# A change to a kernel

A Trainium2 kernel in raw Bass. Each change is traced through the code before it is run; then its result is given, and at the end why.

## The inputs

From the reference program:

~~~python
D_MODEL = 1024
BATCH = 1
SEQ = 512
DEPTH = 2
DEC_BATCH = 8
DEC_SEQ = 8
PAST_LEN = 2048
PAGE_SIZE = 128
HEAD_DIM = 64
MIX_WIDTH = 3 * D_MODEL // 4
MEM_WIDTH = D_MODEL - MIX_WIDTH
MEM_HEADS = MEM_WIDTH // HEAD_DIM
N_MEM = 256
N_HEADS = MIX_WIDTH // HEAD_DIM
KV_HEADS = 4
GROUP = N_HEADS // KV_HEADS
KV_WIDTH = KV_HEADS * HEAD_DIM
CONV_WIDTH = 3
CMP_BLOCK = 32
CMP_STRIDE = 16
SEL_BLOCK = 64
N_SEL = 16
WINDOW = 512
ROT_DIM = HEAD_DIM // 4
ROPE_THETA = 500000.0
NORM_EPS = 1e-6
FORCE_BONUS = 1e4
Q_BLOCK = 64
N_CONV_LAYERS = (DEPTH + 1) // 2
N_NSA_LAYERS = DEPTH // 2
CONV_SPLITS = (MEM_WIDTH, MEM_WIDTH, MIX_WIDTH, MIX_WIDTH, MIX_WIDTH, MIX_WIDTH)
NSA_SPLITS = (MEM_WIDTH, MEM_WIDTH, MIX_WIDTH) + (KV_WIDTH,) * 6 + (3 * N_HEADS, MIX_WIDTH)
CONV_IN = sum(CONV_SPLITS)
NSA_IN = sum(NSA_SPLITS)
kernel_name = 'hybrid_shortconv_nsa_memory_decoder_step'
_drawn_inputs = setup_inputs
def setup_inputs(seed: int = 0) -> dict:
    key = jax.random.key(seed)
    ks = jax.random.split(key, 24)
    f32 = jnp.float32
    n_pages = PAST_LEN // PAGE_SIZE
    n_used = DEC_BATCH * n_pages
    n_pool = n_used + max(1, n_used // 4)
    w_keep = min(WINDOW, PAST_LEN)
    def nrm(k, shape, s=1.0):
        return s * jax.random.normal(k, shape, f32)
    page_table = jax.random.permutation(ks[6], n_pool)[:n_used].reshape(DEC_BATCH, n_pages).astype(jnp.int32)
    return {
        'x_prompt': nrm(ks[0], (BATCH, SEQ, D_MODEL)),
        'x_sample': nrm(ks[1], (DEC_BATCH, DEC_SEQ, D_MODEL)),
        'mem_prompt': nrm(ks[2], (BATCH, N_MEM, D_MODEL)),
        'cache_mem_kv': nrm(ks[3], (DEPTH, DEC_BATCH, N_MEM, 2, MEM_HEADS, HEAD_DIM)),
        'cache_cmp_kv': nrm(ks[4], (N_NSA_LAYERS, n_pool, PAGE_SIZE, 2, KV_HEADS, HEAD_DIM)),
        'cache_sel_kv': nrm(ks[5], (N_NSA_LAYERS, n_pool, PAGE_SIZE, 2, KV_HEADS, HEAD_DIM)),
        'page_table': page_table,
        'state_conv': nrm(ks[7], (N_CONV_LAYERS, DEC_BATCH, CONV_WIDTH - 1, MIX_WIDTH)),
        'state_win_kv': nrm(ks[8], (N_NSA_LAYERS, DEC_BATCH, w_keep, 2, KV_HEADS, HEAD_DIM)),
        'norm_g': 1.0 + nrm(ks[9], (DEPTH, D_MODEL), 0.1),
        'final_norm_g': 1.0 + nrm(ks[10], (D_MODEL,), 0.1),
        'mem_norm_g': 1.0 + nrm(ks[11], (DEPTH, D_MODEL), 0.1),
        'w_mem_kv': nrm(ks[12], (DEPTH, D_MODEL, 2 * MEM_WIDTH), D_MODEL ** -0.5),
        'w_in_conv': nrm(ks[13], (N_CONV_LAYERS, D_MODEL, CONV_IN), D_MODEL ** -0.5),
        'conv_w': nrm(ks[14], (N_CONV_LAYERS, CONV_WIDTH, MIX_WIDTH), CONV_WIDTH ** -0.5),
        'w_in_nsa': nrm(ks[15], (N_NSA_LAYERS, D_MODEL, NSA_IN), D_MODEL ** -0.5),
        'cmp_pos_w': (CMP_BLOCK ** -0.5) * (1.0 + nrm(ks[16], (N_NSA_LAYERS, 2, CMP_BLOCK, HEAD_DIM), 0.2)),
        'cmp_phi': nrm(ks[17], (N_NSA_LAYERS, 2, HEAD_DIM, HEAD_DIM), HEAD_DIM ** -0.5),
        'w_out': nrm(ks[18], (DEPTH, D_MODEL, D_MODEL), D_MODEL ** -0.5),
    }
def setup_inputs(seed=0):
    import zlib
    import numpy as np
    out = dict(_drawn_inputs(seed))
    spreads = {}
    factors = {'cache_sel_kv': 4.319}
    for name, (base, spread) in spreads.items():
        noise = np.random.default_rng([zlib.crc32(name.encode()), seed]).standard_normal(out[name].shape)
        drawn = base * np.exp(spread * noise) if base else spread * noise
        out[name] = jnp.asarray(drawn.astype(out[name].dtype))
    for name, factor in factors.items():
        out[name] = (out[name] * factor).astype(out[name].dtype)
    return out
~~~

## The kernel

This version passes the check below. Parts that the changes do not touch are left out, as marked.

~~~python
from contextlib import ExitStack
import numpy as np
import concourse.bass as bass
from concourse import mybir
F32 = mybir.dt.float32
I32 = mybir.dt.int32
ALU = mybir.AluOpType
ACT = mybir.ActivationFunctionType
AX = mybir.AxisListType.X
D = 1024
KD = D // 128
SEQ = 512
NB, NT = 8, 8
NS = NB * NT
PT = SEQ // 128
# ... lines 16 to 69 left out
for _n, _w in [("ident", 128), ("causal", 128), ("cmp_add", 128), ("cmp_mul", 128), ("same_gt", 128),
# ... lines 71 to 95 left out
        NSA_WORK += [(_n, "gate", b, [(0, 1), (2, 3), (4, 5), (0, 1)][b - 4]) for b in range(4, 8)]
    else:
        NSA_WORK += [(_n, "full", t, (t,)) for t in range(TT)]
C0_BLOCKS = 4
SILUS = 8
MEM_TURNS = [("k", 0), ("k", 1), ("p", 0), ("p", 1), ("k", 2), ("k", 3), ("p", 2), ("p", 3), ("k", 4), ("k", 5),
             ("p", 4), ("p", 5), ("s", 0), ("p", 6), ("p", 7), ("k", 6), ("k", 7), ("s", 1), ("s", 2), ("s", 3)]
def mem_taker(kind, i):
    return "A" if kind == "k" or i % 2 else "D"
# ... lines 105 to 110 stand in the diff
    def value(self, each, plus, base=0):
        rest = base + each * self.n + plus
        if isinstance(self.i, int):
            return self.i * self.per * each + rest
        assert rest > 0
        return self.i * (self.per * each) + rest
    def at(self, stride, plus=0):
        return self.i * (self.per * stride) + (self.n * stride + plus)
class Links:
# ... lines 120 to 126 left out
    def link(self, ins):
        self.did(ins)
        self.settle()
# ... lines 130 to 134 left out
def build(nc, I, O):
    ctx = ExitStack()
    with ctx:
# ... lines 138 to 141 left out
        PS = ctx.enter_context(nc.psum_tensor("PS", [128, 8, 512], F32))
        gates_dram = nc.dram_tensor("gates_scratch", [NS, 36], F32, kind="Internal").ap()
# ... lines 144 to 176 left out
        P1.append(at(20992, 1280).rearrange("p (t c) -> p t c", t=TT))
# ... lines 178 to 194 left out
        QT = at(26112, 3072).rearrange("p (r g c) -> p r g c", r=3, g=2)
# ... lines 196 to 213 left out
        SP = [at(2560 * n, 2560) for n in range(3)]
        PT_ = [at(13312 + 2560 * n, 2560) for n in range(2)]
        FUT = at(7680, 512)
        CSP = at(12288, 512)
        CPT = at(12800, 512)
# ... lines 219 to 300 left out
        pa_s, pa_m, pa_p, pa_n, pa_t, pa_ca, pa_cd, pa_v, pa_mix = [
            sem("pa_" + n) for n in ("scored", "max", "probs", "normed", "p_turned", "copied_act", "copied_dve",
                                     "values", "mixed")]
        pc_s, pc_m, pc_p, pc_n, pc_t, pc_c = [
            sem("pc_" + n) for n in ("scored", "shifted", "probs", "normed", "p_turned", "copied")]
# ... lines 306 to 341 left out
            return 2 * (x % 2) + gg
        def p_blocks(b):
            if b < 2:
                return [(b, ti, 0, 128 * ti) for ti in range(PT)]
            if b < 4:
                return [(b - 2, ti, 1, 128 * (ti - 1)) for ti in range(1, PT)] + [(b - 2, 3, 3, 384)]
            return [(gg, ti, 2, 256 * gg + 128 * (ti - 2)) for gg in range(2) for ti in (2, 3)]
        def p_column(gg, j):
# ... lines 350 to 356 stand in the diff
        def mem_turn(kind, i):
            return MEM_TURNS.index((kind, i))
        def mem_bank(kind, i):
            return 4 + mem_turn(kind, i) % 2
        def mem_took(l, n):
            who = mem_taker(*MEM_TURNS[n])
            each = [mem_taker(*w) for w in MEM_TURNS]
            return mt_a if who == "A" else mt_d, l * each.count(who) + each[:n + 1].count(who)
# ... lines 365 to 393 left out
        def _(sp):
# ... lines 395 to 502 left out
            sp.wait_ge(pa_t, BANKS_OF_P * (UNITS - 2))
            quad_load(sp, 0, 2, range(2), sa_lo)
            sp.wait_ge(pa_t, BANKS_OF_P * (UNITS - 1))
            quad_load(sp, 0, 3, range(2), sa_lo)
            sp.wait_ge(pa_s, PT * UNITS)
# ... lines 508 to 537 left out
        def _(pool):
# ... lines 539 to 607 left out
            pool.wait_ge(pa_t, BANKS_OF_P * (UNITS - 2))
            quad_load(pool, 0, 2, range(2, 4), sa_hi)
            pool.wait_ge(pa_t, BANKS_OF_P * (UNITS - 1))
# ... lines 611 to 621 left out
        def _(act):
# ... lines 623 to 650 left out
            for l in range(2):
                for m in range(2):
                    act.wait_ge(product, 2 * l + m + 1)
                    nc.scalar.copy(MKV[l][:, m, :], PS[:, 2 * l + m, :]).then_inc(kv_taken, 1)
            for l in range(2):
                act.wait_ge(kt_turned, l + 1)
                nc.scalar.copy(KTm[l].rearrange("p g m -> p (g m)"), PS[:, 4 + l, :]).then_inc(kt_taken, 1)
# ... lines 658 to 668 left out
            def copy_rows(b):
                for r in range(2):
                    act.wait_ge(cp_sum, 2 * b + r + 1)
                    nc.scalar.copy(CR[r], PS[:, 6 + r, :]).then_inc(cp_rows, 1)
# ... lines 673 to 676 left out
            def keep_blocks(b):
                act.wait_ge(cp_phi, b + 1)
                nc.scalar.copy(KC[:, :, b, 0:NC], PS[:, 7, 0:256].rearrange("p (g n) -> p g n", g=2)[:, :, 0:NC])
                nc.scalar.copy(VC[0:NC, b, :], PS[0:NC, 7, 256:512]).then_inc(cp_took, 1)
            for c in range(CT):
# ... lines 682 to 691 left out
                nc.scalar.copy(Cb[:, 384:576], PS[:, 4, 0:192]).then_inc(c_copied, 1)
# ... lines 693 to 707 left out
            def mem_act(l):
# ... lines 709 to 714 left out
                def exps(n):
                    T, pr = l * PT + n, n % 2
                    act.wait_ge(ma_m, 2 * (T + 1))
                    if n >= 2:
                        act.wait_ge(ma_t, 2 * (T - 1))
                    for h in range(4):
                        nc.scalar.activation(Pm[pr][:, h, :], PS[:, 2 * pr + h % 2, 256 * (h // 2):256 * (h // 2) + 256],
                                             ACT.Exp, bias=rs(60 + 8 * pr + h, 61 + 8 * pr + h),
                                             accum_out=rs(76 + 8 * pr + h, 77 + 8 * pr + h)).then_inc(ma_p, 1)
                def keys(b):
# ... lines 725 to 727 left out
                    nc.scalar.copy(KTb[l][b % 4].rearrange("p g m -> p (g m)"), PS[:, mem_bank("k", b), :]).then_inc(mt_a, 1)
                def probs(i):
                    n, g = i // 2, i % 2
                    act.wait_ge(ma_t, 2 * PT * l + i + 1)
                    nc.scalar.copy(PTm[l][g][:, :, 128 * n:128 * n + 128],
# ... lines 733 to 742 left out
                def sample_probs(p):
# ... lines 744 to 746 left out
                    nc.scalar.copy(SPTm[l][p % 2], PS[:, mem_bank("s", p), :]).then_inc(mt_a, 1)
                exps(0)
                keys(0)
                keys(1)
                exps(1)
# ... lines 752 to 754 left out
                exps(2)
                sample_exps(0)
                probs(3)
                exps(3)
# ... lines 759 to 781 left out
            for e, (n, kind, i, banks) in enumerate(NSA_WORK):
                c = CHUNK_ORDER[n]
                act.wait_ge(product, PBASE[B_N] + e + 1)
                if kind == "gate":
# ... lines 786 to 789 left out
                elif kind == "half":
                    if i < PT:
                        ins = nc.scalar.copy(P1[c][:, i, :], PS[:, i, 0:256])
                    else:
                        nc.scalar.copy(P1[c][0:NS, i, 0:128], PS[0:NS, i, 0:128])
                        ins = nc.scalar.copy(P1[c][0:NS, i, 128:256], PS[NS:128, i, 0:128])
                elif i < PT:
                    ins = nc.scalar.copy(P1[c][:, i, :], PS[:, i, :])
                else:
                    nc.scalar.copy(P1[c][0:NS, i, 0:256], PS[0:NS, i, 0:256])
                    ins = nc.scalar.copy(P1[c][0:NS, i, 256:512], PS[NS:128, i, 0:256])
# ... lines 801 to 815 left out
            for j in range(10):
                act.wait_ge(r_turned, j + 1)
                if j < 6:
                    nc.scalar.activation(QT[:, j // 2, j % 2, :], PS[:, j % 4, :], ACT.Copy, scale=-SCALE).then_inc(r_took, 1)
                else:
                    K = (KTs, KTw)[(j - 6) // 2]
                    nc.scalar.copy(K[:, j % 2, :], PS[:, j % 4, :]).then_inc(r_took, 1)
            act.wait_ge(cp_sum, PAGE_TILES // 2 + PT)
            nc.scalar.copy(CRp[0:NCP, :], PS[0:NCP, 2, :]).then_inc(cp_rows, 1)
            act.wait_ge(cp_turned, NB + 1)
            nc.scalar.copy(BLp[:, :, 0:NCP], PS[:, 3, :].rearrange("p (s c) -> p s c", s=4)[:, :, 0:NCP]
# ... lines 827 to 829 left out
            for gg in range(2):
                nc.scalar.copy(KCp[64 * gg:64 * gg + 64, :, 32 * gg:32 * gg + NCP],
                               PS[64 * gg:64 * gg + 64, 5, 0:256].rearrange("p (g n) -> p g n", g=2)[:, :, 0:NCP])
            for h in range(KVH):
                ins = nc.scalar.copy(VCp[32 * h:32 * h + NCP, h // 2, 64 * (h % 2):64 * (h % 2) + 64],
                                     PS[0:NCP, 5, 256 + 64 * h:320 + 64 * h])
            ins.then_inc(cp_took, 1)
            def cmp_exps(r):
                act.wait_ge(pc_m, r + 1)
                nc.scalar.activation(CSP, CSP, ACT.Exp, scale=-1.0).then_inc(pc_p, 1)
            def cmp_copy(r):
# ... lines 841 to 847 stand in the diff
                ti = KEY_TILES[0][i]
                nk, o = 128 * (ti + 1), KEY_TILES[1][ti]
                act.wait_ge(pa_m, 4 * u + i + 1)
                for gg in range(2):
                    S = SP[u % 3][:, 1280 * gg + o:1280 * gg + o + nk]
                    c = 4 * gg + ti
                    ins = nc.scalar.activation(S, S, ACT.Exp, bias=unit_stats(u, "max")[:, c:c + 1], scale=-1.0,
                                               accum_out=unit_stats(u, "sum")[:, c:c + 1])
                ins.then_inc(pa_p, 1)
            def copies(u, b):
                g = BANKS_OF_P * u + b
# ... lines 859 to 877 stand in the diff
                    cmp_exps(u // 4 + 1)
                if u % 4 == 3 and u // 4 < 2:
                    cmp_copy(u // 4 + 1)
            def front(t, prev):
                def took(first, last):
                    for j in range(first, last):
                        act.wait_ge(sa_ft, t.value(10, j + 1, base=START.sa_ft))
                        if j < 8:
                            nc.scalar.copy(skv(t.at(1), j // 2)[:, 2 * (j % 2):2 * (j % 2) + 2, 0:256],
                                           PS[:, 6 + j % 2, :].rearrange("p (q c) -> p q c", q=2)).then_inc(sa_fa, 1)
                        else:
                            nc.scalar.copy(SWKT[:, j - 8, :], PS[:, 6 + j % 2, :]).then_inc(sa_fa, 1)
# ... lines 890 to 913 left out
            def back(t, fronts):
                for j in range(0, 6, 2):
                    act.wait_ge(sa_bt, t.value(6, j + 1, base=START.sa_bt))
                    act.wait_ge(sa_used, t.value(6, j - 1, base=START.sa_used))
                    nc.scalar.copy(SPT[0], PS[:, 6, :].rearrange("p (s c) -> p s c", s=4)).then_inc(sa_ba, 1)
# ... lines 919 to 925 left out
        def _(pe):
            def mm(out, lhsT, rhs, start=True, stop=True):
                return nc.tensor.matmul(out, lhsT, rhs, start=start, stop=stop, skip_group_check=True)
            def turn(out, in_):
                return nc.tensor.transpose(out, in_, ident[0:in_.shape[0], 0:in_.shape[0]])
            pe.wait_ge(const_in, 48)
            def norm_turns(first, count):
                for j in range(first, first + count):
                    pe.wait_ge(scaled, j + 1)
                    for half in range(2):
# ... lines 936 to 938 left out
                        for k in range(4):
                            ins = turn(PS[:, n % 4, 128 * k:128 * k + 128],
# ... lines 941 to 944 left out
            for l in range(2):
                pe.wait_ge(w_in[l], 16)
                for m in range(2):
                    for k in range(KD):
                        ins = mm(PS[:, 2 * l + m, :], memT[l][:, k, 128 * m:128 * m + 128], W[l][:, k, :],
                                 k == 0, k == KD - 1)
                    ins.then_inc(product, 1)
            for l in range(2):
                pe.wait_ge(kv_taken, 2 * (l + 1))
                for g in range(2):
                    for m in range(2):
                        ins = turn(PS[:, 4 + l, 256 * g + 128 * m:256 * g + 128 * m + 128],
                                   MKV[l][:, m, 128 * g:128 * g + 128])
                ins.then_inc(kt_turned, 1)
            def chunk(src, Wb, taken, beside=None):
                for t in range(TT):
                    if taken is not None:
                        pe.wait_ge(*taken(t))
                    for k in range(KD):
                        if t < PT:
                            ins = mm(PS[:, t, :], src[:, k, 128 * t:128 * t + 128], Wb[:, k, :], k == 0, k == KD - 1)
                        else:
                            for h in range(2):
                                ins = mm(PS[64 * h:64 * h + 64, t, 0:256], src[:, k, SEQ:SEQ + NS],
# ... lines 969 to 976 left out
            for i in range(C0_BLOCKS):
                for k in range(KD):
                    mm(PS[:, 2 * i, 0:384], W[0][:, k, 128 * i:128 * i + 128], HT[:, k, 0:384], k == 0, k == KD - 1)
                    ins = mm(PS[:, 2 * i + 1, 0:192], W[0][:, k, 128 * i:128 * i + 128], HT[:, k, 384:576], k == 0,
# ... lines 981 to 983 left out
            def sums(A, Bp, p, tiles, per, name, out):
                n, o = per * tiles, per * (tiles - 1 - p)
                mm(out, C(name)[:, o:o + n], A, p == 0, False)
                mm(out, C(name)[:, o + 1:o + 1 + n], Bp, False, p == tiles - 1).then_inc(cp_sum, 1)
            def turn_blocks(rows, bank, nch):
                for s in range(4):
                    ins = turn(PS[:, bank, 128 * s:128 * s + nch], rows[0:nch, 128 * s:128 * s + 128])
                ins.then_inc(cp_turned, 1)
            def phi(BL, bank, nch):
                for g in range(2):
                    mm(PS[:, bank, 128 * g:128 * g + nch], S("phi_k"), BL[:, g, 0:nch])
                for g in range(2):
                    ins = mm(PS[0:nch, bank, 256 + 128 * g:384 + 128 * g], BL[:, 2 + g, 0:nch], S("phi_v"))
                ins.then_inc(cp_phi, 1)
            def page_sums(T):
# ... lines 999 to 1006 left out
                for tp in range(2):
                    for m in range(2):
                        p = 64 * tp + 32 * m
                        ins = mm(PS[p:p + 32, 6 + r, :], C("chunk4")[:, o:o + 32], rows_of(T - 1 + tp)[m])
# ... lines 1011 to 1047 left out
            def mem_pe(l):
# ... lines 1049 to 1052 left out
                def scores(n):
                    T, pr = l * PT + n, n % 2
                    if n >= 2:
                        pe.wait_ge(ma_p, 4 * (T - 1))
                    for h in range(4):
                        o = 64 * (h % 2)
                        ins = mm(PS[:, 2 * pr + h % 2, 256 * (h // 2):256 * (h // 2) + 256],
                                 MQT[l][o:o + 64, h // 2, 128 * n:128 * n + 128], KTm[l][o:o + 64, h // 2, :])
                    ins.then_inc(ma_s, 1)
# ... lines 1062 to 1070 left out
                def values(g):
                    pe.wait_ge(*mem_took(l, mem_turn("p", 6 + g)))
                    if g == 0:
                        pe.wait_ge(ma_p, 4 * PT * (l + 1))
                    for m in range(2):
                        for hh in range(2):
                            h = 256 + 128 * g + 64 * hh
                            ins = mm(PS[64 * hh:64 * hh + 64, g, :], MKV[l][:, m, h:h + 64], PTm[l][g][:, 2 * hh + m, :],
                                     m == 0, m == 1)
                    ins.then_inc(ma_o, 1)
# ... lines 1081 to 1101 left out
                def sample_turns(p):
                    pe.wait_ge(ms_p, NB // 2 * l + p + 1)
                    bank_free("s", p)
                    for i in range(2):
                        for m in range(2):
                            c = 128 * (2 * i + m)
                            ins = turn(PS[:, mem_bank("s", p), c:c + 128], SPs[l][(2 * p + i) % 4][:, 128 * m:128 * m + 128])
                    ins.then_inc(ms_t, 1)
                def sample_values(p):
# ... lines 1111 to 1113 left out
                    for i in range(2):
                        b = 2 * p + i
                        pe.wait_ge(ms_vin[b % 4], 32 * l + 16 * (b // 4 + 1))
                        for m in range(2):
                            for h in range(4):
                                c = 128 * (2 * i + m) + 32 * h
                                ins = mm(PS[32 * h:32 * h + 32, 2, 64 * b:64 * b + 64], SPTm[l][p % 2][:, c:c + 32],
                                         MCv[b % 4][:, m, 64 * h:64 * h + 64], m == 0, m == 1)
                    ins.then_inc(ms_o, 1)
                scores(0)
                scores(1)
# ... lines 1125 to 1128 left out
                scores(2)
# ... lines 1130 to 1134 left out
                scores(3)
# ... lines 1136 to 1146 left out
                values(0)
                values(1)
# ... lines 1149 to 1157 left out
                for b in range(NB):
                    ins = turn(PS[0:HD, 4 + b // 4, 128 * (b % 4):128 * (b % 4) + 128], SOm[l][:, b, :])
# ... lines 1160 to 1180 left out
            for e, (n, kind, i, banks) in enumerate(NSA_WORK):
# ... lines 1182 to 1189 left out
                for k in range(KD):
                    first, last = k == 0, k == KD - 1
                    if kind == "gate":
                        o = 128 * i if CHUNK_ORDER[n] == 0 else 256 + 128 * (i - 2) if i < 4 else 128 * (i - 4)
                        mm(PS[:, banks[0], 0:384], W[w][:, k, o:o + 128], HT[:, k, 0:384], first, last)
                        ins = mm(PS[:, banks[1], 0:192], W[w][:, k, o:o + 128], HT[:, k, 384:576], first, last)
                    else:
                        wide = 512 if kind == "full" else 256
                        if i < PT:
                            ins = mm(PS[:, i, 0:wide], HT[:, k, 128 * i:128 * i + 128], W[w][:, k, 0:wide], first, last)
                        else:
                            for h in range(2):
                                ins = mm(PS[64 * h:64 * h + 64, i, 0:wide // 2], HT[:, k, SEQ:SEQ + NS],
# ... lines 1203 to 1206 left out
            for j in range(TT):
                for k in range(KD):
                    ins = mm(PS[:, 5, 36 * j:36 * j + 36], HT[:, k, 128 * j:128 * j + 128], Wg[:, k, :], k == 0, k == KD - 1)
# ... lines 1210 to 1216 left out
            for j in range(10):
                if j >= 4:
                    pe.wait_ge(r_took, j - 3)
                for t in range(PT):
# ... lines 1221 to 1225 left out
                    ins = turn(PS[:, j % 4, 128 * t:128 * t + 128], src)
                ins.then_inc(r_turned, 1)
            for j in range(6):
                r, g = j // 2, j % 2
                src = P1[1 + r // 2][0:NS, PT, 256 * (r % 2) + 128 * g:256 * (r % 2) + 128 * g + 128]
                ins = turn(PS[:, 6, 64 * j:64 * j + 64], src)
            ins.then_inc(r_turned, 1)
            for j in range(4):
                src = P1[3 + j // 2][0:NS, PT, 256 + 128 * (j % 2):384 + 128 * (j % 2)]
                ins = turn(PS[:, 7, 64 * j:64 * j + 64], src)
            ins.then_inc(r_turned, 1)
            pe.wait_ge(r_took, 10)
            for p in range(PT):
                pe.wait_ge(cp_ra, NB * NTL + p + 1)
                pe.wait_ge(cp_rb, NB * NTL + p + 1)
                sums(PA[p % 2], PB[p % 2], p, PT, 8, "chunk", PS[0:8 * PT, 2, :])
            pe.wait_ge(cp_rows, 2 * NB + 1)
            turn_blocks(CRp, 3, NCP)
# ... lines 1244 to 1261 stand in the diff
                    return
                r, gp, s = unit(u)
                x, ti = 4 * u + i, KEY_TILES[0][i]
                nk = 128 * (ti + 1)
                if x >= 2:
                    pe.wait_ge(pa_m, x - 1)
                for gg in range(2):
                    o = 64 * gg
                    ins = mm(PS[:, score_bank(x, gg), 0:nk], QT[o:o + 64, r, gp, 128 * ti:128 * ti + 128],
                             (KTs, KTw)[s][o:o + 64, gp, 0:nk])
                ins.then_inc(pa_s, 1)
# ... lines 1273 to 1283 stand in the diff
                if s == 0:
                    pe.wait_ge(pc_c, r + 1)
# ... lines 1286 to 1293 stand in the diff
                        ins = mm(PS[64 * gg:64 * gg + 64, 6, 128 * j:512], P1[4 + s][:, j, h:h + 64],
                                 PT_[u % 2][:, c:c + n], False, s == 1 and j == PT - 1)
                ins.then_inc(pa_v, 1)
# ... lines 1297 to 1321 stand in the diff
                pe.wait_ge(sa_ba, t.value(3, -3, base=START.sa_ba))
                pe.wait_ge(sa_bd, t.value(3, -3, base=START.sa_bd))
                for j in range(10):
                    if j >= 2:
                        pe.wait_ge(sa_fa if FRONT[j - 2] == "A" else sa_fd, front_value(t, j - 2))
                    if j < 8:
                        if j % 2 == 0:
                            places = 2 if j else 3
                            pe.wait_ge(sa_lo[j // 2][number % places], 32 * (number // places + 1))
                            pe.wait_ge(sa_hi[j // 2][number % places], 32 * (number // places + 1))
                        for q in range(2):
                            for g in range(2):
                                ins = turn(PS[:, 6 + j % 2, 256 * q + 128 * g:256 * q + 128 * g + 128],
                                           skv(number, j // 2)[:, 2 * (j % 2) + q, 128 * g:128 * g + 128])
                    else:
                        if j == 8:
                            pe.wait_ge(sa_w[number % 3], 16 * (number // 3 + 1))
                        for p in range(4):
                            ins = turn(PS[:, 6 + j % 2, 128 * p:128 * p + 128], SWI[number % 3][:, p, 128 * (j - 8):128 * (j - 7)])
                    ins.then_inc(sa_ft, 1)
                    if j == 1:
                        pe.wait_ge(sa_new, t.value(1, 0))
                        for g in range(2):
                            ins = mm(PS[:, 5, 0:NC], QZ[:, g, number, :],
                                     KC[:, g, bass.ds(t.at(1), 1), 0:NC].rearrange("p a n -> p (a n)"), g == 0, g == 1)
                        ins.then_inc(sa_cs, 1)
                    if j == 7:
                        pe.wait_ge(sa_cn, t.value(1, 1))
                        mm(PS[:, 5, 384:384 + NC], C("same_gt"), SPC[n][:, 0:NC]).then_inc(sa_imp, 1)
            def out_turn(number):
                pe.wait_ge(sa_mix, number)
                turn(PS[0:HD, 1, 0:128], SO).then_inc(sa_y, 1)
            def middle(t):
# ... lines 1355 to 1360 left out
                def four(lower, upper):
                    for gp in range(2):
                        for o, parts in ((0, lower), (1, upper)):
                            g, p = 2 * gp + o, 64 * o
                            for bank, c, w, K in parts:
                                ins = mm(PS[32 * g:32 * g + 32, bank, c:c + w],
                                         QZ[p:p + 64, gp, number, 32 * g:32 * g + 32], K(p, gp))
# ... lines 1368 to 1371 left out
                def part(c):
                    return [(c, 0, 512, lambda p, gp: skv(number, c)[p:p + 64, :, 128 * gp:128 * gp + 128])]
                def new(s):
                    return 5, 128 + 64 * s, 64, lambda p, gp: Kn[p:p + 64, s, gp, :]
                both([(4, 0, 512, lambda p, gp: SWKT[p:p + 64, gp, :])], [new(0), new(1)]).then_inc(sa_part, 1)
# ... lines 1377 to 1381 left out
            def back(t, fronts):
# ... lines 1383 to 1391 left out
                def turns(j):
                    if j < 2:
                        pe.wait_ge(sa_fa, t.value(FRONT.count("A"), FRONT.count("A") * fronts + j - 1))
                    pe.wait_ge(sa_ba if j % 2 == 0 else sa_bd, t.value(3, j // 2, base=START.sa_ba))
                    for q, (p, _, _, _, _) in enumerate(tiles[4 * j:4 * j + 4]):
                        ins = turn(PS[0:p.shape[1], 6 + j % 2, 128 * q:128 * q + 128], p)
                    ins.then_inc(sa_bt, 1)
                pe.wait_ge(sa_p, t.value(3, 2, base=START.sa_p))
                turns(0)
                pe.wait_ge(sa_p, t.value(3, 3, base=START.sa_p))
                for j in range(6):
                    if j < 5:
                        turns(j + 1)
                    pe.wait_ge(sa_ba if j % 2 == 0 else sa_bd, t.value(3, j // 2 + 1, base=START.sa_ba))
                    for q, (p, v, out, first, last) in enumerate(tiles[4 * j:4 * j + 4]):
                        for g in range(KVH):
                            ins = mm(out[32 * g:32 * g + 32], SPT[j % 2][0:p.shape[1], q, 32 * g:32 * g + 32],
# ... lines 1409 to 1419 left out
        def _(dve):
            lk = Links(dve, dve_links)
            tt, tcopy, ts = nc.vector.tensor_tensor, nc.vector.tensor_copy, nc.vector.tensor_scalar
# ... lines 1423 to 1429 left out
            def take_h(j, outs):
                for half in range(2):
                    n = 2 * j + half
                    dve.wait_ge(h_turned, n + 1)
                    for dst, g in outs:
                        ins = tt(dst[:, 4 * half:4 * half + 4, :],
# ... lines 1436 to 1440 left out
            lk.link(nc.vector.memset(at(25856, 256), 0.0))
            for r in range(2):
                for tp in range(2):
                    for m in range(2):
# ... lines 1445 to 1447 left out
                        ins = tcopy(SEL[r][p:p + 32, first + skip:first + 32], ident[p:p + 32, p + skip:p + 32])
# ... lines 1449 to 1455 left out
            def page_tile(T):
# ... lines 1457 to 1461 left out
                tt(tile_view(made[0]), tile_view(PG[T % 2]), tile_pos("tile_pos0"), ALU.mult).then_inc(cp_a, 1)
                tt(tile_view(made[1]), tile_view(PG[T % 2]), tile_pos("tile_pos1"), ALU.mult).then_inc(cp_b, 1)
                dve.wait_ge(cp_a, T + 1)
                tt(made[0][:, 0:1024], made[0][:, 0:1024], made[0][:, 1024:2048], ALU.add).then_inc(cp_half, 1)
                dve.wait_ge(cp_b, T + 1)
                tt(made[1][:, 0:1024], made[1][:, 0:1024], made[1][:, 1024:2048], ALU.add).then_inc(cp_half, 1)
# ... lines 1468 to 1470 left out
                tt(rows[0], made[0][:, 0:512], made[0][:, 512:1024], ALU.add).then_inc(cp_ra, 1)
                dve.wait_ge(cp_half, 2 * T + 2)
                tt(rows[1], made[1][:, 0:512], made[1][:, 512:1024], ALU.add).then_inc(cp_rb, 1)
# ... lines 1474 to 1480 left out
            for c in range(CT):
# ... lines 1482 to 1501 left out
                tcopy(CS[:, 18 * c:18 * c + 2], Up[:, 512:514]).then_inc(state_kept, 1)
# ... lines 1503 to 1516 left out
                tt(Y[:, 384:576], Y[:, 384:576], PS[:, 5, 0:192], ALU.mult).then_inc(b_used, 1)
# ... lines 1518 to 1525 left out
            def mem_dve(l, YT):
# ... lines 1527 to 1532 left out
                tcopy(QZm[l][:, :, :, 0:NT], MQT[l][:, :, SEQ:SEQ + NS].rearrange("p g (b t) -> p g b t", b=NB)
# ... lines 1534 to 1541 left out
                def norm(n):
                    T, pr = l * PT + n, n % 2
                    w = rs(92 + 4 * pr, 96 + 4 * pr)
                    dve.wait_ge(ma_p, 4 * (T + 1))
                    lk.link(nc.vector.reciprocal(w, rs(76 + 8 * pr, 80 + 8 * pr)))
                    for h in range(4):
                        ins = ts(Pm[pr][:, h, :], Pm[pr][:, h, :], w[:, h:h + 1], None, ALU.mult)
                    ins.then_inc(ma_n, 1)
                def probs(i):
                    n, g = i // 2, i % 2
                    dve.wait_ge(ma_t, 2 * PT * l + i + 1)
                    tcopy(PTm[l][g][:, :, 128 * n:128 * n + 128],
# ... lines 1554 to 1558 left out
                def sample_probs(p):
# ... lines 1560 to 1562 left out
                    tcopy(SPTm[l][p % 2], PS[:, mem_bank("s", p), :]).then_inc(mt_d, 1)
                def gated(g):
                    dve.wait_ge(ma_o, 2 * l + g + 1)
                    tt(YT[:, g, 0:SEQ], PS[:, g, :], MGT[l][:, g, 0:SEQ], ALU.mult).then_inc(ma_done, 1)
                maxes(0)
                maxes(1)
                norm(0)
                probs(0)
                maxes(2)
                norm(1)
# ... lines 1573 to 1575 left out
                norm(2)
# ... lines 1577 to 1579 left out
                norm(3)
# ... lines 1581 to 1587 left out
                lk.link(nc.vector.reciprocal(rs(104, 112), rs(104, 112)))
                dve.wait_ge(ms_o, NB // 2 * (l + 1))
                tt(SOm[l], PS[:, 2, :].rearrange("p (b d) -> p b d", b=NB), bc(rs(104, 112), HD), ALU.mult).then_inc(ms_n, 1)
                dve.wait_ge(ms_y, l + 1)
                for h in range(4):
                    o, g = 64 * (h % 2), h // 2
                    ins = tt(YT[o:o + 64, g, SEQ:SEQ + NS].rearrange("p (b t) -> p b t", b=NB),
# ... lines 1595 to 1598 left out
            def add_out(first, l):
                for n in range(2):
                    for t in range(TT):
# ... lines 1602 to 1604 left out
                        if t < PT:
                            xs = X[:, t, 512 * n:512 * n + 512]
                            tt(xs, xs, PS[:, t, :], ALU.add).then_inc(out_added, 1)
                        else:
                            for h in range(2):
                                xs = X[0:NS, t, 512 * n + 256 * h:512 * n + 256 * h + 256]
                                ins = tt(xs, xs, PS[NS * h:NS * h + NS, t, 0:256], ALU.add)
# ... lines 1612 to 1614 left out
            def finish(t):
# ... lines 1616 to 1619 left out
                lk.link(nc.vector.reciprocal(q, q))
# ... lines 1621 to 1640 left out
            for g in range(KVH):
                o, gp = 64 * (g % 2), g // 2
                for r in range(GRP):
                    ins = ts(QZ[o:o + 64, gp, :, 32 * g + 8 * r:32 * g + 8 * r + 8],
                             PS[o:o + 64, 6, 64 * (2 * r + gp):64 * (2 * r + gp) + 64].rearrange("p (b t) -> p b t", b=NB),
# ... lines 1646 to 1648 left out
            tcopy(Kn.rearrange("p s g n -> p (s g n)"), PS[:, 7, 0:256]).then_inc(r_spread, 2)
            for p in range(PT):
                if p >= 2:
                    dve.wait_ge(cp_sum, PAGE_TILES // 2 + p - 1)
                tt(heads(PA[p % 2][:, 0:256]), heads(P1[2][:, p, 256:512]), row_pos("pos0", 0), ALU.mult)
                tt(heads(PA[p % 2][:, 256:512]), heads(P1[3][:, p, 0:256]), row_pos("pos0", 1), ALU.mult
# ... lines 1655 to 1658 left out
            dve.wait_ge(kv_stored, KV_STORED)
            lk.did(nc.vector.memset(FUT[:, 0:384], 0.0))
            lk.link(ts(FUT[:, 384:512], C("causal"), -1.0, None, ALU.mult))
            def each(ap):
                return ap.rearrange("p (t g n) -> p t g n", t=PT, g=KVH)
            def seen(name):
                return C(name).rearrange("p (t n) -> p t n", t=PT).unsqueeze(2).to_broadcast([128, PT, KVH, 32])
            def cmp_shift(r):
                low = rs(300, 316).rearrange("p (t g) -> p t g", t=PT)
# ... lines 1668 to 1674 stand in the diff
                total, w = [rs(o, o + 16).rearrange("p (t g) -> p t g", t=PT) for o in (316, 332)]
                dve.wait_ge(pc_p, r + 1)
                lk.link(tt(each(CSP), each(CSP), seen("cmp_mul"), ALU.mult))
                lk.link(nc.vector.tensor_reduce(total, each(CSP), AX, ALU.add))
                lk.link(ts(w, total, 1e-30, None, ALU.max))
                lk.link(nc.vector.reciprocal(w, w))
                lk.link(tt(w, w, Gate[:, 0:PT, 4 * r:4 * r + 4], ALU.mult))
                tt(each(CSP), each(CSP), bc(w, 32), ALU.mult).then_inc(pc_n, 1)
            def lows(u, i):
                if u >= UNITS:
                    return
                x, ti = 4 * u + i, KEY_TILES[0][i]
                nk, o = 128 * (ti + 1), KEY_TILES[1][ti]
                dve.wait_ge(pa_s, x + 1)
                if u >= 3:
                    dve.wait_ge(pa_t, BANKS_OF_P * (u - 2))
                    dve.wait_ge(pa_n, 2 * (u - 2))
                for gg in range(2):
                    c = 4 * gg + ti
                    ins = causal_add(SP[u % 3][:, 1280 * gg + o:1280 * gg + o + nk], PS[:, score_bank(x, gg), 0:nk],
                                     FUT[:, 512 - nk:512], 1.0, 3e38, ALU.add, ALU.min, unit_stats(u, "max")[:, c:c + 1])
                ins.then_inc(pa_m, 1)
            def norm(u):
                if u >= UNITS:
                    return
                r, gp, s = unit(u)
                w = unit_stats(u, "weight")
                w3 = w.rearrange("p (g t) -> p g t", g=2)
                c = 12 * (s + 1) + 4 * r + 2 * gp
                dve.wait_ge(pa_p, 4 * (u + 1))
                lk.link(ts(w, unit_stats(u, "sum"), 1e-30, None, ALU.max))
                lk.link(nc.vector.reciprocal(w, w))
                lk.link(tt(w3, w3, Gate[:, 0:PT, c:c + 2].rearrange("p t g -> p g t"), ALU.mult))
                for gg in range(2):
                    for ti in range(PT):
                        o = 1280 * gg + KEY_TILES[1][ti]
                        S = SP[u % 3][:, o:o + 128 * (ti + 1)]
                        ins = ts(S, S, w[:, 4 * gg + ti:4 * gg + ti + 1], None, ALU.mult)
                    ins.then_inc(pa_n, 1)
            def copies(u, b):
                g = BANKS_OF_P * u + b
# ... lines 1716 to 1739 stand in the diff
                if u % 4 == 1 and u // 4 < 2:
                    cmp_shift(u // 4 + 1)
                if u % 4 == 2 and u // 4 < 2:
                    cmp_norm(u // 4 + 1)
            mix(5)
            def front(t, prev):
                n = t.n % 2
                def took(j):
                    dve.wait_ge(sa_ft, t.value(10, j + 1, base=START.sa_ft))
                    tcopy(skv(t.at(1), j // 2)[:, 2 * (j % 2):2 * (j % 2) + 2, 0:256], PS[:, 6 + j % 2, :].rearrange("p (q c) -> p q c", q=2)
                          ).then_inc(sa_fd, 1)
                def cmp_max():
                    dve.wait_ge(sa_cs, t.value(1, 1))
                    nc.vector.tensor_reduce(rs(140, 141), PS[:, 5, 0:NC], AX, ALU.max, negate=True).then_inc(sa_cm, 1)
# ... lines 1754 to 1759 left out
                lk.link(ts(rs(155, 156), rs(141, 142), 1e-30, None, ALU.max))
                lk.link(nc.vector.reciprocal(rs(155, 156), rs(155, 156)))
# ... lines 1762 to 1765 left out
                lk.link(tcopy(SIMP[:, 1:1 + NC], PS[:, 5, 384:384 + NC]))
                lk.link(tt(SCH, SIMP[:, 1:129], SIMP[:, 0:128], ALU.add))
                lk.link(nc.vector.tensor_reduce(SSC[:, 0:NSB - 1], SCH.rearrange("p (n c) -> p n c", c=4), AX, ALU.add))
                lk.link(tt(SS2[:, 0:NSB], SSC[:, 0:NSB], C("forced")[:, 0:NSB], ALU.add))
                for k in range(2):
                    step_dve()
                    lk.link(nc.vector.max(SM8, SS2[:, 0:NSB]))
                    step_dve()
                    lk.link(nc.vector.match_replace(SS2[:, 0:NSB], SM8, SS2[:, 0:NSB], -1.0))
                ts(SMB[:, 0:NSB], SS2[:, 0:NSB], 0.0, NEG, ALU.is_ge, ALU.mult).then_inc(sa_mask, 1)
            def masks(t, cmp_max):
# ... lines 1777 to 1781 left out
                lk.did(tcopy(SNM, cst[:, bass.ds(t.at(-NT, CONST["new_add"][0] + NT * (NB - 1)), 64)]))
                lk.link(tt(PS[:, 4, 0:8], PS[:, 4, 0:8], C("win_add"), ALU.add))
# ... lines 1784 to 1786 left out
                lk.link(nc.vector.tensor_reduce(rs(147, 148), PS[:, 4, :], AX, ALU.max))
# ... lines 1788 to 1806 left out
            def back(t, fronts):
                def took(j):
# ... lines 1809 to 1811 left out
                    tcopy(SPT[1][:, 0:k, :], PS[:, 7, 0:128 * k].rearrange("p (s c) -> p s c", s=k)).then_inc(sa_bd, 1)
                took(1)
                dve.wait_ge(sa_p, t.value(3, 3, base=START.sa_p))
                lk.link(tt(rs(153, 154), rs(153, 154), rs(154, 155), ALU.add))
                lk.link(ts(rs(156, 158), rs(152, 154), 1e-30, None, ALU.max))
                lk.link(nc.vector.reciprocal(rs(156, 158), rs(156, 158)))
                gr = Grow[:, bass.ds(t.at(1), 1), :].squeeze(1)
                lk.did(tcopy(rs(170, 173), gr))
                lk.link(tt(rs(158, 160), rs(156, 158), gr[:, 1:3], ALU.mult))
# ... lines 1821 to 1823 left out
                lk.link(ts(SO, PS[:, 1, 0:HD], rs(170, 171), None, ALU.mult))
                took(5)
                dve.wait_ge(sa_used, t.value(6, 6, base=START.sa_used))
                lk.link(stt(SO, PS[:, 1, HD:2 * HD], rs(159, 160), SO, ALU.mult, ALU.add))
                stt(SO, PS[:, 0, 0:HD], rs(158, 159), SO, ALU.mult, ALU.add).then_inc(sa_mix, 1)
                dve.wait_ge(sa_y, t.value(1, 1, base=START.sa_y))
                for g in range(KVH):
                    o, gp = 64 * (g % 2), g // 2
                    ins = tcopy(HT[o:o + 64, 2 + gp:7 + gp:2, bass.ds(t.at(NT, SEQ), NT)],
# ... lines 1833 to 1840 left out
            lk.link(nc.vector.memset(SSC, 0.0))
            sample_phase(front, middle, back)
            dve.wait_ge(sa_done, START.sa_done + NB)
            tt(HT[:, 2:8, SEQ:SEQ + NS], HT[:, 2:8, SEQ:SEQ + NS], ZT[:, :, SEQ:SEQ + NS], ALU.mult).then_inc(sz_done, 1)
# ... lines 1845 to 1852 left out
def pair_value(t, each):
    return t.i * each + (t.n // 2 + 1) * each
def constants():
# ... lines 1856 to 1863 left out
    seen = (16 * np.arange(32)[None, None, :] + 31 <= q_pos).reshape(128, 128)
    put("cmp_add", np.where(seen, 0.0, NEG))
    put("cmp_mul", seen)
# ... lines 1867 to 1947 left out
~~~

## The check

Each version is built for the chip and then run in the instruction-level simulator with its race detector on. The run must end, and the outputs must be finite and agree with the reference within bounds. A version can fail by a data race, a semaphore race, a deadlock, NaN or inf, wrong values, a read of memory that it has not written, or a refusal by the build. The simulator fills memory that was never written with NaN and refuses most reads of bytes that still belong to an earlier tile. The race detector takes semaphore waits and drains, with what follows from them, as order. Queue order serves between TensorE's matmuls and transposes, except in the row-tile case below; on another engine it does not order a compute instruction's write after an earlier compute instruction's read, whatever the distance. It also counts as data races, when nothing orders them, two engines on one PSUM bank and 32-partition quadrant, reads included; two matmuls from different row tiles of one tiling mode into one bank and quadrant; and two Pool instructions in which different Q7 cores both read or both write the same 16 partitions, the cores being counted from each operand's start partition. A wait on an engine's compute instruction covers its earlier compute instructions. Most reads of SBUF or PSUM bytes last written under another tensor's name are refused, padding included.

## Change 1, to the kernel above

~~~diff
--- before.py
+++ after.py
@@ -105,6 +105,16 @@
 KEY_TILES = [(3, 2, 1, 0), (0, 128, 384, 768)]
 UNITS = 2 * GRP * 2
 BANKS_OF_P = 5
+ACT_COPIES = 4
+P_USERS = [("cmp_scores", 0)]
+for _u in range(UNITS):
+    P_USERS += [("turns", BANKS_OF_P * _u + _b) for _b in range(BANKS_OF_P)]
+    if _u in (0, 3, 7):
+        P_USERS.append(("cmp_turns", (_u + 1) // 4))
+    if _u in (1, 4):
+        P_USERS.append(("cmp_scores", 1 + _u // 4))
+def p_bank(*user):
+    return (4, 5, 7)[P_USERS.index(user) % 3]
 class Turn:
     def __init__(self, i, n, per):
         self.i, self.n, self.per = i, n, per
@@ -350,7 +360,14 @@
             return (512 * gg, 1024 + 512 * gg, 2048 + 256 * gg, 1408 + 512 * gg)[j]
         def copied(g):
             u, b = g // BANKS_OF_P, g % BANKS_OF_P
-            return (pa_ca, 3 * u + b + 1) if b < 3 else (pa_cd, 2 * u + b - 2)
+            rest = BANKS_OF_P - ACT_COPIES
+            return (pa_ca, ACT_COPIES * u + b + 1) if b < ACT_COPIES else (pa_cd, rest * u + b - ACT_COPIES + 1)
+        def p_released(*user):
+            i = P_USERS.index(user)
+            if i < 3:
+                return None
+            kind, n = P_USERS[i - 3]
+            return {"turns": lambda: copied(n), "cmp_scores": lambda: (pc_m, n + 1), "cmp_turns": lambda: (pc_c, n + 1)}[kind]()
         def unit_stats(u, what):
             o = 200 + 32 * (u % 3) + {"max": 0, "sum": 8, "weight": 16}[what]
             return rs(o, o + 8)
@@ -841,7 +858,7 @@
                 act.wait_ge(pc_t, r + 1)
                 if r:
                     act.wait_ge(pa_v, 4 * r - 1)
-                nc.scalar.copy(CPT, PS[:, 7, :]).then_inc(pc_c, 1)
+                nc.scalar.copy(CPT, PS[:, p_bank("cmp_turns", r), :]).then_inc(pc_c, 1)
             def exps(u, i):
                 if u >= UNITS:
                     return
@@ -859,19 +876,27 @@
                 act.wait_ge(pa_t, g + 1)
                 if u >= 2:
                     act.wait_ge(pa_v, u - 1)
-                nc.scalar.copy(PT_[u % 2][:, 512 * b:512 * b + 512], PS[:, 4 + g % 2, :]).then_inc(pa_ca, 1)
+                nc.scalar.copy(PT_[u % 2][:, 512 * b:512 * b + 512], PS[:, p_bank("turns", g), :]).then_inc(pa_ca, 1)
             for i in range(PT):
                 exps(0, i)
             cmp_exps(0)
+            copies(0, 0)
+            copies(0, 1)
             for i in range(PT):
                 exps(1, i)
+            for b in range(2, ACT_COPIES):
+                copies(0, b)
+            exps(2, 0)
             cmp_copy(0)
-            for u in range(UNITS):
+            for i in range(1, PT):
+                exps(2, i)
+            for u in range(1, UNITS):
                 copies(u, 0)
                 copies(u, 1)
                 exps(u + 2, 0)
                 copies(u, 2)
                 exps(u + 2, 1)
+                copies(u, 3)
                 exps(u + 2, 2)
                 exps(u + 2, 3)
                 if u % 4 == 1 and u // 4 < 2:
@@ -1244,18 +1269,22 @@
             pe.wait_ge(cp_cols, NB + 1)
             phi(BLp, 5, NCP)
             pe.wait_ge(cp_took, NB + 1)
+            def p_turn(*user):
+                if p_released(*user):
+                    pe.wait_ge(*p_released(*user))
+                return p_bank(*user)
             def cmp_scores(r):
-                if r:
-                    pe.wait_ge(pc_c, r)
+                bank = p_turn("cmp_scores", r)
                 for ti in range(PT):
                     for gp in range(2):
-                        ins = mm(PS[:, 7, 128 * ti + 64 * gp:128 * ti + 64 * gp + 64], QT[:, r, gp, 128 * ti:128 * ti + 128],
+                        ins = mm(PS[:, bank, 128 * ti + 64 * gp:128 * ti + 64 * gp + 64], QT[:, r, gp, 128 * ti:128 * ti + 128],
                                  KCp[:, gp, :])
                 ins.then_inc(pc_s, 1)
             def cmp_turns(r):
                 pe.wait_ge(pc_n, r + 1)
+                bank = p_turn("cmp_turns", r)
                 for ti in range(PT):
-                    ins = turn(PS[:, 7, 128 * ti:128 * ti + 128], CSP[:, 128 * ti:128 * ti + 128])
+                    ins = turn(PS[:, bank, 128 * ti:128 * ti + 128], CSP[:, 128 * ti:128 * ti + 128])
                 ins.then_inc(pc_t, 1)
             def scores(u, i):
                 if u >= UNITS:
@@ -1273,11 +1302,10 @@
             def turns(u, b):
                 g = BANKS_OF_P * u + b
                 pe.wait_ge(pa_n, 2 * u + (1 if b in (0, 2) else 2))
-                if g >= 2:
-                    pe.wait_ge(*copied(g - 2))
+                bank = p_turn("turns", g)
                 for gg, ti, j, c in p_blocks(b):
                     o = 1280 * gg + KEY_TILES[1][ti] + 128 * j
-                    ins = turn(PS[:, 4 + g % 2, c:c + 128], SP[u % 3][:, o:o + 128])
+                    ins = turn(PS[:, bank, c:c + 128], SP[u % 3][:, o:o + 128])
                 ins.then_inc(pa_t, 1)
             def values(u):
                 r, gp, s = unit(u)
@@ -1286,8 +1314,8 @@
                     if u:
                         pe.wait_ge(pa_mix, u // 2)
                     mm(PS[:, 6, :], VCp[:, gp, :], CPT, True, False)
-                pe.wait_ge(pa_ca, 3 * (u + 1))
-                pe.wait_ge(pa_cd, 2 * (u + 1))
+                pe.wait_ge(pa_ca, ACT_COPIES * (u + 1))
+                pe.wait_ge(pa_cd, (BANKS_OF_P - ACT_COPIES) * (u + 1))
                 for j in range(PT):
                     for gg in range(2):
                         h, c, n = 128 * gp + 64 * gg, p_column(gg, j), 512 - 128 * j
@@ -1297,25 +1325,35 @@
             for i in range(PT):
                 scores(0, i)
             cmp_scores(0)
-            for i in range(PT):
-                scores(1, i)
+            scores(1, 0)
+            scores(1, 1)
+            turns(0, 0)
+            turns(0, 1)
+            scores(1, 2)
+            scores(1, 3)
+            turns(0, 2)
+            turns(0, 3)
+            scores(2, 0)
+            scores(2, 1)
+            turns(0, 4)
             cmp_turns(0)
-            for u in range(UNITS):
+            scores(2, 2)
+            scores(2, 3)
+            for u in range(1, UNITS):
                 turns(u, 0)
                 turns(u, 1)
                 scores(u + 2, 0)
                 scores(u + 2, 1)
-                if u:
-                    values(u - 1)
+                values(u - 1)
                 turns(u, 2)
                 turns(u, 3)
                 scores(u + 2, 2)
                 scores(u + 2, 3)
                 turns(u, 4)
-                if u % 4 == 0 and u // 4 < 2:
-                    cmp_scores(u // 4 + 1)
-                if u % 4 == 3 and u // 4 < 2:
-                    cmp_turns(u // 4 + 1)
+                if u in (1, 4):
+                    cmp_scores(1 + u // 4)
+                if u in (3, 7):
+                    cmp_turns((u + 1) // 4)
             values(UNITS - 1)
             def front(t, prev):
                 n, number = t.n % 2, t.at(1)
@@ -1668,7 +1706,7 @@
                 dve.wait_ge(pc_s, r + 1)
                 if r:
                     dve.wait_ge(pc_t, r)
-                lk.link(tt(each(CSP), each(PS[:, 7, :]), seen("cmp_add"), ALU.subtract))
+                lk.link(tt(each(CSP), each(PS[:, p_bank("cmp_scores", r), :]), seen("cmp_add"), ALU.subtract))
                 lk.link(nc.vector.tensor_reduce(low, each(CSP), AX, ALU.min))
                 tt(each(CSP), each(CSP), bc(low, 32), ALU.subtract).then_inc(pc_m, 1)
             def cmp_norm(r):
@@ -1716,24 +1754,29 @@
                 dve.wait_ge(pa_t, g + 1)
                 if u >= 2:
                     dve.wait_ge(pa_v, u - 1)
-                tcopy(PT_[u % 2][:, 512 * b:512 * b + 512], PS[:, 4 + g % 2, :]).then_inc(pa_cd, 1)
+                tcopy(PT_[u % 2][:, 512 * b:512 * b + 512], PS[:, p_bank("turns", g), :]).then_inc(pa_cd, 1)
             def mix(p):
                 dve.wait_ge(pa_v, 2 * (p + 1))
                 tt(HT[:, 2 + p, 0:SEQ], PS[:, 6, :], ZT[:, p, 0:SEQ], ALU.mult).then_inc(pa_mix, 1)
             for i in range(PT):
                 lows(0, i)
             cmp_shift(0)
+            norm(0)
             for i in range(PT):
                 lows(1, i)
-            norm(0)
             cmp_norm(0)
-            for u in range(UNITS):
+            norm(1)
+            lows(2, 0)
+            lows(2, 1)
+            copies(0, 4)
+            lows(2, 2)
+            lows(2, 3)
+            for u in range(1, UNITS):
                 norm(u + 1)
                 lows(u + 2, 0)
                 lows(u + 2, 1)
                 if u >= 2 and u % 2 == 0:
                     mix(u // 2 - 1)
-                copies(u, 3)
                 lows(u + 2, 2)
                 lows(u + 2, 3)
                 copies(u, 4)
~~~

### Trace

1. The hunks in order.
- Hunk 1 adds `ACT_COPIES = 4`, the list `P_USERS` and `p_bank`, which rotates PSUM banks 4, 5, 7.
- Hunk 2 changes `copied(g)` to four ACT copies and one DVE copy per unit, and adds `p_released`, a wait on `pa_ca`, `pa_cd`, `pc_m` or `pc_c` for the user three places earlier.
- Hunk 3 makes `cmp_copy` read the rotated bank.
- Hunk 4 reorders ACT: unit 0 is unrolled and `copies(u, 3)` moves to ACT.
- Hunk 5 gives PE `p_turn`; `cmp_scores` loses its `pc_c` wait; `cmp_scores` and `cmp_turns` use rotated banks.
- Hunk 6 makes `turns` use the rotated bank in place of `4 + g % 2`.
- Hunk 7 changes the counts in `values` to 4(u+1) and (u+1).
- Hunk 8 reorders PE: unit 0 is unrolled, `cmp_scores(1 + u // 4)` runs at u = 1 and 4, `cmp_turns` at u = 3 and 7.
- Hunk 9 makes `cmp_shift` read the rotated bank.
- Hunk 10 reorders DVE: `norm(0)` and `norm(1)` come earlier, unit 0 is unrolled, only `copies(u, 4)` remains.

2. Numbering of `P_USERS`, with GRP = 3 and UNITS = 12. Write cs for cmp_scores, ct for cmp_turns, and t for a turns index g. cs0 = 0; t0..t4 = 1..5; ct0 = 6; t5..t9 = 7..11; cs1 = 12; t10..t14 = 13..17; t15..t19 = 18..22; ct1 = 23; t20..t24 = 24..28; cs2 = 29; t25..t29 = 30..34; t30..t34 = 35..39; t35..t39 = 40..44; ct2 = 45; t40 = 46 onwards. Does PE issue in this order? Prologue: cs0, t0 to t4, ct0. Loop: five turns per unit, cs1 after t9, ct1 after t19, cs2 after t24, ct2 after t39. The orders agree.

3. Do the rotated banks meet others? `score_bank` gives 2*(x%2)+gg, banks 0 to 3, and `values` writes bank 6. Bank 5 was last written by `phi(BLp, 5, NCP)` and read by ACT before `cp_took`; PE waits `cp_took, NB + 1` before t0 takes bank 5. Bank 4 held the fifth NSA row tile. The printed ACT P1 copies of it precede the ACT copy that raises `cp_took`, so that wait covers those reads. The gate readers are in left-out lines.

4. Counts of `copied`. ACT now copies b = 0..3 in order: unit 0 makes 0, 1, then 2, 3, and each later unit makes 0, 1, 2, 3. So `pa_ca` is 4u+b+1 after copy (u, b). DVE copies only b = 4, so `pa_cd` is u+1, and rest*u + 4 - 4 + 1 = u+1 agrees. `values(u)` waits 4(u+1) and u+1. For u = 11 these are 48 and 12, the totals.

5. Overwrite of `PT_[u % 2]`: each copy with u >= 2 waits `pa_v` >= u-1, so `values(u-2)` has completed. The moved b = 3 copy keeps this wait, being inside ACT's `copies`.

6. Prologue trip. PE: scores(0,*), cs0 in bank 4, scores(1,0) and scores(1,1). t0 (index 1, bank 5) needs `pa_n` 1, from DVE `norm(0)`, which follows lows(0,*) and cmp_shift(0) and needs ACT `exps(0, *)`: `pa_p` 4. t2 is index 3 and waits cs0: `pc_m` 1, from `cmp_shift(0)`, already ahead in DVE order. scores(1,2), x = 6, waits `pa_m` 5, which is lows(1,0), after norm(0) on DVE. t4 is index 5, user 2 is t1: `pa_ca` 2, made by ACT `copies(0, 1)` before exps(1,*). ct0 is index 6, user 3 is t2: `pa_ca` 3, and ACT makes it after exps(1,*), which need only lows(1,*). DVE `cmp_norm(0)` needs `pc_p` 1, which ACT makes early. `norm(1)` needs `pa_p` 8. PE's scores(2,0), x = 8, needs `pa_m` 7. ACT exps(2,0) before `cmp_copy(0)` needs `pa_m` 9, from DVE lows(2,0), whose scores(2,0) precede t4 and ct0 on PE. No cycle.

7. Unit 1 and cs1. DVE at u = 1: norm(2), lows(3,*), copies(1,4), then `if u % 4 == 1 and u // 4 < 2: cmp_shift(u // 4 + 1)` is cmp_shift(1). cs1 is issued by PE after t9 at u = 1. Its three-later successor is index 15 = t12, at u = 2, b = 2, waiting `pc_m` 2. PE reaches cs1 in iteration 1 without that value, so cmp_shift(1) can run. This user closes.

8. The same question for cs2, index 29: who takes its bank next? Index 32. t25 = 30, t26 = 31, t27 = 32, and t27 is `turns(5, 2)`. `p_released` gives `(pc_m, n + 1)` = (`pc_m`, 3). Who makes `pc_m` 3? The printed increment is the last `tt` of `cmp_shift`, so it takes `cmp_shift(2)`. The DVE line `u % 4 == 1 and u // 4 < 2` runs that at u = 5, not u = 4, at the end of iteration 5 after `copies(u, 4)`.

9. Follow DVE iteration 5: norm(6), lows(7,0), lows(7,1), lows(7,2), lows(7,3), copies(5,4), cmp_shift(2). No mix, as 5 is odd. lows(7,2) has x = 30 and waits `pa_s` 31. PE iteration 5: turns(5,0), turns(5,1), scores(7,0) x = 28, scores(7,1) x = 29, values(4), then turns(5,2), and only later scores(7,2), x = 30. PE stands at turns(5,2) for `pc_m` 3 with `pa_s` at 30. DVE stands at lows(7,2) for `pa_s` 31, ahead of the instruction that raises `pc_m` to 3. Neither can move. Even past lows, copies(5,4) would wait `pa_t` 30, which is turns(5,4), also behind turns(5,2) on PE.

10. Could something else raise these semaphores? `pc_m` is raised only in `cmp_shift` in printed code, and ACT waits on it in `cmp_exps`. `pa_s` is raised only in PE's `scores`. Each engine runs its own stream in order through its waits, so the cycle does not depend on timing. The hunk and the following context lines on DVE are contiguous, so no unseen line moves cmp_shift(2) earlier. The old code gave cs2 bank 7 to itself, and `turns` waited only for copies, so u = 5 was harmless there.

11. Remaining places. cmp_shift(r) still waits `pc_t` r, so CSP's earlier readers are done. `cmp_copy(r)` waits `pa_v` 4r-1; CPT's last reader before it is values(4r-2), issued in PE iteration 4r-1 ahead of ct(r). ct2 (45) frees index 48, which is t42 at u = 8, b = 2, after ACT's `cmp_copy(2)` at the end of u = 7. All sound, but the ct2 parts are never reached.

12. Weighing: banks, counts and overwrite waits check out in the traced lines. The `pc_m` 3 wait at `turns(5, 2)` closes a cycle between PE and DVE on every schedule. No earlier race was found. The forecast is a hang in unit 5.

Verdict before the run: it deadlocks (chance of passing: 3 in 100).

### Result

The version deadlocked.

~~~text
DeadlockException: Deadlock detected!
simulate(): machine quiescent with 13 timeline(s) still parked — deadlock:
  Core 0: PE waits for DVE, DVE waits for PE.
  Core 0: PE is stuck at I-7561 (Matmult, kernel.py:955): pc_shifted (Sem193) is 2 and must be >= 3. DVE I-11122 (TensorTensor, kernel.py:1711) would add 1, but comes 15 instructions after I-11105, where DVE is stuck.
  Core 0: DVE is stuck at I-11105 (EventSemaphore, just before kernel.py:1732): pa_scored (Sem183) is 30 and must be >= 31. PE I-7573 (Matmult, kernel.py:953) would add 1, but comes 10 instructions after I-7561, where PE is stuck; 17 more instructions would add to it.
  Core 0: PL is stuck at I-3168 (TensorLoad, kernel.py:399): pa_p_turned (Sem187) is 27 and must be >= 50. PE I-7564 (Matmult, kernel.py:955) would add 1, but comes 3 instructions after I-7561, where PE is stuck; 32 more instructions would add to it.
  Core 0: SP is stuck at I-2103 (TensorLoad, kernel.py:399): pa_p_turned (Sem187) is 27 and must be >= 50. PE I-7564 (Matmult, kernel.py:955) would add 1, but comes 3 instructions after I-7561, where PE is stuck; 32 more instructions would add to it.
  Core 0: ACT is stuck at I-4690 (EventSemaphore, jus
~~~

## Trying a fix

Steps 8 and 9 found this: PE at I-7561 is `turns(5, 2)`, needing `pc_shifted` 3 while it is 2; DVE at I-11105 is `lows(7, 2)`, needing `pa_scored` 31 at 30. `cmp_shift(2)` must run in DVE iteration 4, as `cmp_scores(2)` does on PE.

~~~diff
--- before.py
+++ after.py
@@ -1781,6 +1781,6 @@
                 lows(u + 2, 3)
                 copies(u, 4)
-                if u % 4 == 1 and u // 4 < 2:
-                    cmp_shift(u // 4 + 1)
+                if u in (1, 4):
+                    cmp_shift(1 + u // 4)
                 if u % 4 == 2 and u // 4 < 2:
                     cmp_norm(u // 4 + 1)
~~~

`cmp_shift(2)` now follows `copies(4, 4)`; its waits, `pc_s` 3 and `pc_t` 2, come from PE iterations 4 and 3, before `turns(5, 2)`. `cmp_shift(1)` stays at u = 1. `pc_t` 2 also protects CSP from the earlier turns, and ACT's `cmp_exps(2)` at u = 5 still precedes `cmp_norm(2)` at u = 6. Later banks released by `pc_c` 3 look acyclic. The remaining risk is a race or overlay in left-out lines of the later phase, which the hang hid. Chance of passing: 88 in 100.

The patched version passed the check.

The pass bears out that the new order breaks the cycle; the patched version was not run on a chip. The patch cures the fault and keeps the whole bank rotation. The cause's "must run in DVE iteration 4" is too strong: iteration 5 before `lows(7, 2)`, or moving `cmp_scores(2)` later in both PE's order and `P_USERS`, also looks open, untested. It gives up only the later place of `cmp_shift(2)`. The forecast's left-out lines showed no fault.

## Why change 1 failed

The deciding rule comes from the code: each engine meets its waits in its own order, so two waits that each need work behind the other cannot be broken by timing, and a chip would hang too (not run). The Trainium skill's page on debugging hangs lists an unsatisfiable set of semaphore waits as a cause. Before the change, no `turns` waited on `pc_m`.

The trace in hindsight. The forecast was right, by the right cause, and steps 8 and 9 decided it. Step 10 is false in "The old code gave cs2 bank 7 to itself": bank 7 was also used by `cmp_turns`, and `cmp_scores(r)` waited `pc_c` r. Its claim that "`turns` waited only for copies" also omits `pa_n`. Step 1 is false in saying that `norm(1)` comes earlier: in both versions it stands after `cmp_norm(0)` and before `lows(2, 0)`, and only `norm(0)` moves ahead, before `lows(1, *)`. Step 3 left the gate readers to left-out lines. The pass of the patched version settles for the simulator the bank, count and overwrite checks of steps 3 to 5 and 11.

To carry over. When a change puts several kinds of work into one bank rotation, find for each user the instruction that frees its bank. Then check that the freeing engine reaches it before any wait that needs, directly or through another engine, work that the new user's engine issues after the new user. Check this for every user, since the trip at u = 1 can run through while a later one deadlocks.
